# A change to a kernel

A Trainium2 kernel in raw Bass. Each change is traced through the code before it is run; then its result is given, and at the end why.

## The inputs

From the reference program:

~~~python
D_MODEL = 1024
BATCH = 1
SEQ = 256
DEPTH = 2
DEC_BATCH = 8
DEC_SEQ = 1
PAST_LEN = 2048
PAGE_SIZE = 128
N_MIXERS = 2
N_RWKV = (DEPTH + 1) // 2
N_MLA = DEPTH // 2
RW_HEAD = 64
RW_HEADS = D_MODEL // RW_HEAD
RW_DECAY_LORA = 64
RW_AAA_LORA = 64
RW_MV_LORA = 32
RW_GATE_LORA = 128
RW_GN_EPS = 64e-5
MLA_HEADS = 16
MLA_Q_LORA = 384
MLA_KV_LORA = 256
MLA_NOPE = 64
MLA_ROPE = 32
MLA_V = 64
MLA_SCALE = (MLA_NOPE + MLA_ROPE) ** -0.5
ROPE_THETA = 10000.0
Q_BLOCK = 128
PEER_HEADS = 8
PEER_N_KEYS = 128
PEER_N_EXPERTS = PEER_N_KEYS * PEER_N_KEYS
PEER_TOPK = 16
PEER_D_KEY = 256
PEER_BLOCK = 128
NORM_EPS = 1e-6
kernel_name = 'rwkv7_mla_peer_hybrid_step'
F32 = jnp.float32
~~~

The reference program's inputs, by name, type and shape:

~~~text
x_prompt: float32 [1, 256, 1024]
x_sample: float32 [8, 1, 1024]
cache_ckv: float32 [1, 160, 128, 256]
cache_kpe: float32 [1, 160, 128, 32]
page_table: int32 [8, 16]
state_wkv: float32 [1, 8, 16, 64, 64]
state_shift: float32 [1, 8, 1024]
norm_mix: float32 [2, 1024]
norm_ffn: float32 [2, 1024]
rw_mu: float32 [1, 6, 1024]
rw_w_in: float32 [1, 3, 1024, 1024]
rw_w0: float32 [1, 1024]
rw_w1: float32 [1, 1024, 64]
rw_w2: float32 [1, 64, 1024]
rw_a0: float32 [1, 1024]
rw_a1: float32 [1, 1024, 64]
rw_a2: float32 [1, 64, 1024]
rw_v0: float32 [0, 1024]
rw_v1: float32 [0, 1024, 32]
rw_v2: float32 [0, 32, 1024]
rw_g1: float32 [1, 1024, 128]
rw_g2: float32 [1, 128, 1024]
rw_k_k: float32 [1, 1024]
rw_k_a: float32 [1, 1024]
rw_r_k: float32 [1, 16, 64]
rw_ln_w: float32 [1, 1024]
rw_ln_b: float32 [1, 1024]
rw_w_out: float32 [1, 1024, 1024]
mla_w_in: float32 [1, 1024, 672]
mla_q_norm: float32 [1, 384]
mla_kv_norm: float32 [1, 256]
mla_w_qb: float32 [1, 384, 1536]
mla_w_kvb: float32 [1, 256, 2048]
mla_qn_nope: float32 [1, 64]
mla_qn_rope: float32 [1, 32]
mla_kn_nope: float32 [1, 64]
mla_kn_rope: float32 [1, 32]
mla_w_out: float32 [1, 1024, 1024]
peer_w_q: float32 [2, 1024, 2048]
peer_sub_keys: float32 [2, 2, 128, 128]
peer_u: float32 [2, 16384, 1024]
peer_v: float32 [2, 16384, 1024]
~~~

## The kernel

This version passes the check below. Parts that the changes do not touch are left out, as marked.

~~~python
from contextlib import ExitStack
import numpy as np
import concourse.bass as bass
from concourse import mybir
F32 = mybir.dt.float32
F32R = mybir.dt.float32r
BF16 = mybir.dt.bfloat16
I32 = mybir.dt.int32
U32 = mybir.dt.uint32
ALU = mybir.AluOpType
ACT = mybir.ActivationFunctionType
AX = mybir.AxisListType
P = 128
D = 1024
DC = D // P
NP_ = 256
NS = 8
T = NP_ + NS
HEADS = 16
CH = 64
NCH = NP_ // CH
QL, KVL, ROPE = 384, 256, 32
QC = QL // P
SCALE = (64 + 32) ** -0.5
EPS = 1e-6
GN_EPS = 64e-5
NPAGE = 16
PAGES = NS * NPAGE
POOL = (5 * PAGES + 3) // 4
NSLOT = 16
POOL_SLOTS = range(1, NSLOT - 1, 2)
PH = 8
TOPK = 16
TT = [(0, 128), (128, 128), (256, 8)]
NEG = -1e30
VERY_NEG = -3e38
RING = 8
TILES = {}
# ... lines 39 to 44 left out
NTILES = _n
assert NTILES % RING == 0
GR = 2
HALF = P // 2
NG = HALF // GR
OHT = 8
OHS = 3
VECS = ["norm_mix0", "norm_mix1", "norm_ffn0", "norm_ffn1", "mu0", "mu1", "mu2", "mu3", "mu4", "mu5",
        "w0", "a0", "k_k", "k_a", "r_k", "ln_w", "ln_b"]
VCOL = {n: i * DC for i, n in enumerate(VECS)}
# ... lines 55 to 57 left out
NV = VCOL["kn_rope"] + 1
CONSTS = ["ident", "ones", "bd64", "bd32", "rot", "iota", "stack", "half0", "half1", "quar0", "quar1", "quar2", "quar3"]
CCOL = {n: i * P for i, n in enumerate(CONSTS)}
CCOL["amask"] = len(CONSTS) * P
NCONST = (len(CONSTS) + 3) * P
WMASKS = ["strict", "incl"] + [f"level{i}" for i in range(6)]
# ... lines 64 to 93 left out
    def __init__(self, eng):
        self.eng, self.n = eng, {}
    def next(self, sem, k=1):
        v = self.n.get(id(sem), 0) + k
        self.n[id(sem)] = v
        self.eng.wait_ge(sem, v)
    def passed(self, sem, k):
        self.n[id(sem)] = self.n.get(id(sem), 0) + k
    def count(self, sem):
        return self.n.get(id(sem), 0)
def build(nc, x_t, shift_t, vecs, consts, wmasks, rope, wstream, sub_keys, mla_w, page_table, cache_t, cache_n,
          state, y_out, ckv_out, kpe_out, wkv_p_out, shift_out, wkv_s_out):
    ctx = ExitStack()
    with ctx:
        def sb(name, cols, dt=F32):
            return ctx.enter_context(nc.sbuf_tensor(name, [P, cols], dt))
        def sem(name):
            return ctx.enter_context(nc.semaphore(name))
        ARENA = 35240
# ... lines 113 to 124 left out
        ps = ctx.enter_context(nc.psum_tensor("ps", [P, 8, 512], F32))
        scr_in = nc.dram_tensor("scr_in", [6, NS, D], F32).ap()
        scr_y = nc.dram_tensor("scr_y", [NS, D], F32).ap()
        xT = xbuf[:, :].rearrange("p (c t) -> p c t", c=DC)
        xn = xnbuf[:, :].rearrange("p (c t) -> p c t", c=DC)
        def C(name, n=P):
            return cst[:, CCOL[name]:CCOL[name] + n]
        def V(name, i=0, n=1):
            return vec[:, VCOL[name] + i:VCOL[name] + i + n]
        def vb(name, n=T):
            return V(name, 0, DC).unsqueeze(2).broadcast_to([P, DC, n])
        def slot(n):
            s = n % RING
            return ring[:, s * D:(s + 1) * D].rearrange("p (c m) -> p c m", c=DC)
        top = [0]
        def A(cols, *dims):
            a = arena[:, top[0]:top[0] + cols]
            top[0] += cols
            assert top[0] <= ARENA, top[0]
            if len(dims) == 2:
                return a.rearrange("p (a b) -> p a b", b=dims[1])
            if len(dims) == 3:
                return a.rearrange("p (a b c) -> p a b c", b=dims[1], c=dims[2])
            return a
# ... lines 149 to 160 left out
        smp_row = A(6 * 64, 6, 64)
        shift_sb = lw[:, 0:DC * NS].rearrange("p (c b) -> p c b", c=DC)
        rw_top = top[0]
        def over(view, n, *dims):
            a = view.rearrange("p c t -> p (c t)")[:, 0:n]
            if len(dims) == 2:
                return a.rearrange("p (a b) -> p a b", b=dims[1])
            if len(dims) == 3:
                return a.rearrange("p (a b c) -> p a b c", b=dims[1], c=dims[2])
            return a
# ... lines 171 to 186 left out
        st_q = [k_t.rearrange("p c t -> p (c t)")[:, i * D:(i + 1) * D].rearrange("p (v k) -> p v k", v=16) for i in range(2)]
        vflat = hbuf
        st_tmp = vflat[:, 0:D].rearrange("p (v k) -> p v k", v=16)
        skk = rsb[:, 0:16]
        y_smp = rsb[:, 64:128]
# ... lines 192 to 194 left out
        G = arena[:, 0:HALF * T].rearrange("p (n t) -> p n t", n=HALF)
        split_at = HALF * T
        at = [arena_at + 4 * split_at]
        def halves(name, cols):
            a = nc.alloc_sbuf_tensor_at(name, [P, cols], F32R, offset=at[0])
            at[0] += 4 * cols
            assert at[0] <= arena_at + 4 * ARENA
            return a
# ... lines 203 to 208 left out
        PASSES = ((0, 0), (0, 1), (1, 0))
# ... lines 210 to 219 left out
        S = A(3 * 16 * P, 3, 16, P)
# ... lines 221 to 233 left out
        qb = [A(T), A(T)]
        key_of = lambda i, k, nt: i16f[0:nt, i].rearrange("p (h two) k -> p h two k", two=2)[:, :, k, :
                                                          ].unsqueeze(2).broadcast_to([nt, PH, TOPK, TOPK])
        eq_rows = lambda e, nt: e[0:nt].rearrange("p h (a b) -> p h a b", a=TOPK)
        EQ_JOBS = ((0, 0), (0, 1), (1, 0), (1, 1))
        idx = idxb[:, :].rearrange("p (k t) -> p k t", k=3)
# ... lines 240 to 268 left out
        NPG = PAGES * HEADS
        SN = A(2 * NPG, PAGES, 2 * HEADS)
        SS = A(NPG, PAGES, HEADS)
# ... lines 272 to 276 left out
        PR = rs8.rearrange("p c t -> p (c t)")[:, 0:NPG].rearrange("p (g h) -> p g h", h=HEADS)
# ... lines 278 to 287 left out
        ptab = ctx.enter_context(nc.sbuf_tensor("ptab", [1, PAGES], I32))
# ... lines 289 to 292 left out
        for_act = sem("for_act")
        for_dve = sem("for_dve")
        dve_step = sem("dve_step")
        act_step = sem("act_step")
        sq_ready = sem("sq_ready")
        rsq_in = sem("rsq_in")
        rsq_out = sem("rsq_out")
        xn_ready = sem("xn_ready")
        mix_ready = sem("mix_ready")
        lora_ready = sem("lora_ready")
        stat_ready = sem("stat_ready")
        proj_copied = sem("proj_copied")
        smp_ready = sem("smp_ready")
        smp_rows = sem("smp_rows")
        smp_out = sem("smp_out")
        smp_back = sem("smp_back")
        st_in = [sem(f"st_in{i}") for i in range(2)]
        st_done = sem("st_done")
        st_out = sem("st_out")
        ysm_out = sem("ysm_out")
        ysm_back = sem("ysm_back")
        ysm_T = sem("ysm_T")
        ld_scaled = sem("ld_scaled")
        cum_ready = sem("cum_ready")
        e_ready = sem("e_ready")
        ops_ready = sem("ops_ready")
        rows_act = sem("rows_act")
        rows_dve = sem("rows_dve")
        nt_ready = sem("nt_ready")
        lt_ready = sem("lt_ready")
        z_ready = sem("z_ready")
        x_ready = sem("x_ready")
        xt_ready = sem("xt_ready")
        rhs_ready = sem("rhs_ready")
        nwu_ready = sem("nwu_ready")
        ab_ready = sem("ab_ready")
        pair_done = sem("pair_done")
# ... lines 330 to 387 left out
        def page(eng, stream, at, dst, signal):
            phys = eng.value_load(ptab[0:1, bass.ds(at, 1)], min_val=0, max_val=POOL - 1)
            eng.dma_start(dst, stream[bass.ds(phys, 1), :, :].rearrange("o p n -> (o p) n")).then_inc(signal, 16)
        @block.sync
        def _(sp):
# ... lines 393 to 402 left out
            with sp.Fori(1, NTILES // RING) as rnd:
                for n in range(RING):
                    sp.wait_ge(tile_used, rnd * RING + (n + 1 - RING))
                    sp.dma_start(ring[:, n * D:(n + 1) * D],
                                 wstream[bass.ds(rnd * RING + n, 1), :, :].rearrange("o p n -> (o p) n")
                                 ).then_inc(slot_in[n], 16)
        @block.gpsimd
        def _(pool):
            w = Seen(pool)
            def gate_rows(layer):
                for j, (i, k) in enumerate(EQ_JOBS):
                    w.next(eq_made)
                    nc.gpsimd.tensor_tensor(eq_rows(eqs[j % 2], P), eq_rows(eqs[j % 2], P), key_of(i, k, P), ALU.mult
                                            ).then_inc(eq_keys, 1)
                for hf in range(2):
                    sets0 = (2 * layer + hf) * (T // OHT)
                    with pool.Fori(0, T // OHT // OHS) as it:
                        for st in range(OHS):
                            pool.wait_ge(oh2_made, it * OHS + (sets0 + st + 1))
                            nc.gpsimd.tensor_tensor(
                                oh2g[st][:, 2], oh2[st], idxh[:, 4, bass.ds(it * (OHT * OHS) + st * OHT, OHT)
                                                              ].unsqueeze(1).broadcast_to([P, HALF, OHT]), ALU.mult
                                ).then_inc(oh_ready, 1)
            w.next(xn_ready)
            pool.dma_start(shift_out, xn[:, :, NP_ - 1:T]).then_inc(shift_sent, 16)
            for g in range(3):
                pool.wait_ge(smp_rows, 4 * (g + 1))
                pool.dma_start(scr_in[2 * g:2 * g + 2].rearrange("j b n -> b j n"),
                               rows_sb[g].rearrange("b (j n) -> b j n", j=2)).then_inc(smp_out, 16)
            pool.wait_ge(smp_out, 48)
            for j in range(6):
                pool.dma_start(smp_row[:, j, :], scr_in[j].rearrange("b (h v) -> (b h) v", h=HEADS)
                               ).then_inc(smp_back, 16)
            pool.wait_ge(ops_ready, 1)
            for qd in range(4):
                if qd >= 2:
                    pool.wait_ge(st_out, 16 * (qd - 1))
                pool.dma_start(st_q[qd % 2].rearrange("p v k -> p (v k)"), state[:, qd * D:(qd + 1) * D]).then_inc(st_in[qd % 2], 16)
                if qd >= 1:
                    pool.wait_ge(st_done, qd)
                    pool.dma_start(wkv_s_out[:, (qd - 1) * D:qd * D],
                                   st_q[(qd - 1) % 2].rearrange("p v k -> p (v k)")).then_inc(st_out, 16)
            pool.wait_ge(st_done, 4)
            pool.dma_start(wkv_s_out[:, 3 * D:4 * D], st_q[1].rearrange("p v k -> p (v k)")).then_inc(st_out, 16)
            pool.dma_start(scr_y.rearrange("b (h v) -> (b h) v", h=HEADS), y_smp).then_inc(ysm_out, 16)
            pool.wait_ge(ysm_out, 16)
            pool.dma_start(rows_sb[0][:, 0:D], scr_y).then_inc(ysm_back, 16)
            pool.wait_ge(state_ready, NCH)
            pool.dma_start(wkv_p_out, Pst).then_inc(wkv_sent, 16)
            pool.wait_ge(st_out, 64)
            gate_rows(0)
            pool.wait_ge(x_added, 2)
            pool.dma_start(arena[:, 0:2 * 2 * D + DC * KVL], mla_w).then_inc(mla_in, 16)
            pool.dma_start(cs.rearrange("p a b -> p (a b)"), rope.rearrange("p a b -> p (a b)")).then_inc(mla_in, 16)
            pool.wait_ge(kp_ready, 1)
            pool.dma_start(ckv_out, ckv).then_inc(lat_sent, 16)
            pool.dma_start(kpe_out, kp[0:ROPE, :]).then_inc(lat_sent, 16)
            pool.wait_ge(qp_ready, 1)
            for n in range(4):
                page(pool, cache_t, n, cpT[n].rearrange("p a b -> p (a b)"), page_in[n])
# ... lines 463 to 480 left out
        def _(pe):
            w = Seen(pe)
            taken = [0] * 8
            def take(b, n=1):
                if taken[b]:
                    pe.wait_ge(bank_free[b], taken[b])
                taken[b] += n
            def tile(n):
                pe.wait_ge(slot_in[n % RING], 16 * (n // RING + 1))
                return slot(n)
            def mm(out, lhsT, rhs, start=True, stop=True, **kw):
                return nc.tensor.matmul(out, lhsT, rhs, start=start, stop=stop, **kw)
            def group_sums(src, n, lhsT):
                for i in range(n):
                    take(i)
                    mm(ps[:, i, 0:T], lhsT, src[:, i, :]).then_inc(for_dve, 1)
            def row_norm():
                w.next(sq_ready)
                take(0)
                for c in range(DC):
                    last = mm(ps[:, 0, 0:T], C("ones"), xn[:, c, :], c == 0, c == DC - 1)
                last.then_inc(for_dve, 1)
            def project(first, n, src, banks=(0, 1, 2, 3), kc=DC, rows=P):
                for o in range(n):
                    b = banks[o % len(banks)]
                    take(b)
                    wt = tile(first + o)
                    for c in range(kc):
                        last = mm(ps[0:rows, b, 0:T], wt[:, c, 0:rows], src[:, c, :], c == 0, c == kc - 1)
                    last.then_inc(tile_used, 1)
            def turn(out, src, rows=P):
                return nc.tensor.transpose(out, src, C("ident")[0:rows, 0:rows])
# ... lines 513 to 538 left out
            def experts(layer, hf):
# ... lines 540 to 542 left out
                with pe.Fori(0, T // OHT // OHS) as it:
                    for st in range(OHS):
                        pe.wait_ge(bank_free[st], it + free0[st])
                        pe.wait_ge(oh_ready, it * OHS + (sets0 + st + 1))
                        pe.wait_ge(oh1_made, it * OHS + (sets0 + st + 1))
                        for u in range(OHT):
                            for n in range(3):
# ... lines 550 to 557 left out
                def hidden(g, at, it=0):
                    for u in range(GR):
                        b = 2 * (g % 2) + u
                        pe.wait_ge(bank_free[b], it + (base[b] + g // 2))
                        pe.wait_ge(tile_used, it * 8 + (t0 + at + u + 1))
                        for c in range(DC):
                            for n, (i, j) in enumerate(PASSES):
                                last = mm(ps[:, b, 0:T], w_half[i][(at + u) % 4][:, c * P:(c + 1) * P],
                                          x_half[j][:, c, :], c + n == 0, c == DC - 1 and n == 2)
                        last.then_inc(for_act, 1)
                def outputs(g, at, it=0):
                    pe.wait_ge(h_ready, it * 2 + (k * NG + g + 1))
                    pe.wait_ge(tile_used, it * 8 + (t0 + at + GR))
                    for c in range(DC):
                        b = 4 + c % 4
                        pe.wait_ge(bank_free[b], it * 4 + (base[b] + 2 * g + c // 4))
                        for u in range(GR):
                            for n, (i, j) in enumerate(PASSES):
                                last = mm(ps[:, b, 0:T], w_half[i][(at + u) % 4][:, c * P:(c + 1) * P],
                                          h_half[j][:, g % 2 * GR + u, :], u + n == 0, u == GR - 1 and n == 2)
                        last.then_inc(for_dve, 1)
# ... lines 579 to 599 left out
            for name, src, rows in [("w2", lw, 64), ("a2", la, 64), ("g2", lg, 128)]:
                w.next(lora_ready)
                wt = tile(TILES[name])
                for o in range(DC):
                    take(o % 4)
                    last = mm(ps[:, o % 4, 0:T], wt[0:rows, o, :], src[0:rows, :])
                    last.then_inc(tile_used if o == DC - 1 else for_act, 1)
            w.next(stat_ready)
            group_sums(tmp_t, DC, C("bd64"))
# ... lines 609 to 619 left out
            for c in range(DC):
# ... lines 621 to 691 left out
                BK = BKrow.rearrange("p (i j h k) -> p i j h k", i=2, j=2, h=2)
# ... lines 693 to 857 left out
            with pe.Fori(0, NS // 2) as it:
                for r in range(2):
                    pe.wait_ge(bank_free[r], it + base[r])
                    for p in range(NPAGE):
                        n = r * NPAGE + p
                        pe.wait_ge(natp_in[n % NSLOT], it * (16 * 2 * NPAGE // NSLOT) + 16 * (n // NSLOT + 1))
                        pe.wait_ge(bank_free[2 + r], it + base[2 + r]) if p == 0 else None
                        for c in range(2):
                            last = mm(ps[:, 2 * c + r, 0:16], cpN[n % NSLOT][:, c * P:(c + 1) * P],
# ... lines 867 to 885 left out
        def _(dve):
            w = Seen(dve)
            v = nc.vector
            steps = [0]
            def own(ins):
                steps[0] += 1
                ins.then_inc(dve_step, 1)
                dve.wait_ge(dve_step, steps[0])
            def tell(*sems):
                for s in sems:
                    dve.sem_inc(s, 1)
            def tt(out, a, b, op):
                return v.tensor_tensor(out, a, b, op)
            def root(x):
                v.reciprocal(x, x).then_inc(rsq_in, 1)
                w.next(rsq_out)
            def row_norm(gain):
                rs = rsb[:, 0:T]
                w.next(for_dve)
                own(v.tensor_scalar(rs, ps[:, 0, 0:T], 1.0 / D, EPS, ALU.mult, ALU.add))
                tell(bank_free[0])
                root(rs)
                for c in range(DC):
                    last = v.scalar_tensor_tensor(xn[:, c, :], xT[:, c, :], V(gain, c), rs, ALU.mult, ALU.mult)
                last.then_inc(xn_ready, 1)
                w.next(xn_ready)
            def take_sums(n, op):
                for i in range(n):
                    w.next(for_dve)
                    own(op(i))
                    tell(bank_free[i])
            def residual(first):
                for o in range(DC):
                    dve.wait_ge(tile_used, first + o + 1)
                    own(tt(xT[:, o, :], ps[:, o % 4, 0:T], xT[:, o, :], ALU.add))
                    tell(bank_free[o % 4])
                tell(x_added)
# ... lines 923 to 936 left out
            def choose_head(h):
                top16([(v16[0:nt, i, 2 * h + k], i16u[0:nt, i, 2 * h + k], S[0:nt, i, 2 * h + k], S2[0:nt, 2 * i + k])
                       for i, (t0, nt) in enumerate(TT) for k in range(2)])
                for i, (t0, nt) in enumerate(TT):
                    shape = [nt, TOPK, TOPK]
                    last = tt(cand[0:nt, i].rearrange("p (a b) -> p a b", a=TOPK),
                              v16[0:nt, i, 2 * h].unsqueeze(2).broadcast_to(shape),
                              v16[0:nt, i, 2 * h + 1].unsqueeze(1).broadcast_to(shape), ALU.add)
                own(last)
                top16([(ts16[0:nt, i, h], posu[0:nt, i, h], cand[0:nt, i], cand2[0:nt, i])
                       for i, (t0, nt) in enumerate(TT)])
            def gates():
                for i, (t0, nt) in enumerate(TT):
                    own(v.tensor_copy(i16f[0:nt, i], i16u[0:nt, i]))
                    best, pos = ts16[0:nt, i], posu[0:nt, i].rearrange("p h k -> p (h k)")
                    own(v.tensor_copy(smax[0:nt, i], best[:, :, 0:1]))
                    tt(best, best, smax[0:nt, i].broadcast_to([nt, PH, TOPK]), ALU.subtract).then_inc(gate_in, 1)
                    v.tensor_scalar(abu[0:nt, i, 0, :], pos, 4, None, ALU.logical_shift_right)
                    own(v.tensor_scalar(abu[0:nt, i, 1, :], pos, 15, None, ALU.bitwise_and))
                    own(v.tensor_copy(abf[0:nt, i], abu[0:nt, i]))
                def one_hot(e, i, k, nt):
                    return tt(e[0:nt].rearrange("p h (a b) -> p (h a) b", a=TOPK),
                              abf[0:nt, i, k, :].unsqueeze(2).broadcast_to([nt, P, TOPK]),
                              C("iota")[0:nt, 0:TOPK].unsqueeze(1).broadcast_to([nt, P, TOPK]), ALU.is_equal)
                def take(e, i, k, nt):
                    own(v.tensor_reduce(sel[0:nt, i, k, :], e[0:nt].rearrange("p h (a b) -> p (h a) b", a=TOPK), AX.X,
                                        ALU.add))
                def start(j):
                    one_hot(eqs[j % 2], *EQ_JOBS[j], P).then_inc(eq_made, 1)
                def finish(j):
                    w.next(eq_keys)
                    take(eqs[j % 2], *EQ_JOBS[j], P)
                def sample(k):
                    own(one_hot(eqs[2], 2, k, NS))
                    own(tt(eq_rows(eqs[2], NS), eq_rows(eqs[2], NS), key_of(2, k, NS), ALU.mult))
                    take(eqs[2], 2, k, NS)
# ... lines 973 to 982 left out
                for i, (t0, nt) in enumerate(TT):
# ... lines 984 to 987 left out
                    tt(sel[0:nt, i, 2, :].rearrange("p (h k) -> p h k", h=PH), best,
                       sums.broadcast_to([nt, PH, TOPK]), ALU.mult).then_inc(sel_ready, 1)
                    w.next(sel_ready)
            def peer(layer):
# ... lines 992 to 1001 left out
                own(v.tensor_copy(idxh[:, 0:3, :], idx))
                own(tt(rest, idx[:, 2, :], idxh[:, 2, :], ALU.subtract))
                own(v.tensor_copy(idxh[:, 3, :], rest))
                own(tt(rest, rest, idxh[:, 3, :], ALU.subtract))
                v.tensor_copy(idxh[:, 4, :], rest)
                own(v.tensor_copy(keys8, C("iota").unsqueeze(2).broadcast_to([P, P, OHT])))
                tell(idx_ready)
                w.next(xhi_ready)
                own(tt(x_lo[:, :], xnbuf[:, :], x_hi[:, :].bitcast(F32), ALU.subtract))
                for hf in range(2):
                    experts(layer, hf)
                dve.wait_ge(bank_free[7], marks[2 * layer + 1][7] + 2 * NG)
                tell(x_added)
            def experts(layer, hf):
                k = 2 * layer + hf
                sets0 = k * (T // OHT) + OHS * k
                with dve.Fori(0, T // OHT // OHS) as it:
                    for st in range(OHS):
                        these = lambda lo, n: idxh[:, lo:lo + n, bass.ds(it * (OHT * OHS) + st * OHT, OHT)]
                        dve.wait_ge(oh_used, it * OHS + (sets0 + st + 1))
                        tt(oh2[st], keys8[:, hf * HALF:(hf + 1) * HALF, :], these(1, 1).broadcast_to([P, HALF, OHT]),
                           ALU.is_equal).then_inc(oh2_made, 1)
                        tt(oh1[st], keys8, these(0, 1).broadcast_to([P, P, OHT]), ALU.is_equal)
                        dve.wait_ge(oh2_made, it * OHS + (k * (T // OHT) + st + 1))
                        tt(oh2g[st][:, 0:2], oh2[st].unsqueeze(1).broadcast_to([P, 2, HALF, OHT]),
                           these(2, 2).unsqueeze(2).broadcast_to([P, 2, HALF, OHT]), ALU.mult).then_inc(oh1_made, 1)
                base = marks[k]
                for b in range(OHS):
                    dve.wait_ge(bank_free[b], base[b])
                t0 = TILES[f"peer{layer}"] + 2 * HALF * hf
                fd = for_dve_before[k] = w.count(for_dve)
                def lower(at, u, it=0):
                    n = t0 + at + u
                    dve.wait_ge(hi_ready, it * 8 + (k * 4 * NG + at + u + 1))
                    s4 = (at + u) % 4
                    tt(w_half[1][s4], slot(n).rearrange("p c m -> p (c m)"), w_half[0][s4].bitcast(F32),
                       ALU.subtract).then_inc(tile_used, 1)
                def gate(g, it=0):
                    for u in range(GR):
                        b = 2 * (g % 2) + u
                        dve.wait_ge(bank_free[b], it + (base[b] + g // 2 + 1))
                        last = tt(hg[:, b, :], hg[:, b, :],
                                  G[:, bass.ds(it * (2 * GR) + (g * GR + u), 1), :].rearrange("p o t -> p (o t)"),
                                  ALU.mult)
                    last.then_inc(gated, 1)
                def hidden_lower(g, it=0):
                    dve.wait_ge(hhi_ready, it * 2 + (k * NG + g + 1))
                    two = slice(g % 2 * GR, g % 2 * GR + GR)
                    tt(h_half[1][:, two, :], hg[:, two, :], h_half[0][:, two, :].bitcast(F32), ALU.subtract
                       ).then_inc(h_ready, 1)
                def add(g, chunks, it=0):
                    for c in chunks:
                        dve.wait_ge(for_dve, it * 16 + (fd + DC * g + c + 1))
                        tt(xT[:, c, :], ps[:, 4 + c % 4, 0:T], xT[:, c, :], ALU.add).then_inc(bank_free[4 + c % 4], 1)
                for at in (0, 2):
# ... lines 1057 to 1061 left out
                hidden_lower(0)
                with dve.Fori(0, NG // 2 - 1) as it:
                    for g in range(2):
                        add(g, (0,), it)
                        gate(g + 1, it)
                        add(g, (1, 2), it)
                        lower(4 * g + 6, 0, it)
                        add(g, (3, 4), it)
                        lower(4 * g + 6, 1, it)
                        add(g, (5,), it)
                        hidden_lower(g + 1, it)
                        add(g, (6, 7), it)
                        lower(4 * g + 8, 0, it)
                        lower(4 * g + 8, 1, it)
                add(NG - 2, range(4))
                gate(NG - 1)
                add(NG - 2, range(4, 8))
                hidden_lower(NG - 1)
                lower(4 * NG - 2, 0)
                lower(4 * NG - 2, 1)
                add(NG - 1, range(8))
                w.passed(for_dve, DC * NG)
            def sample_quarter(qd):
                st = st_q[qd % 2]
                rr, kr, vr_, kkr, br, dr = (smp_row[:, j, :] for j in range(6))
                row = lambda x: x.unsqueeze(1).broadcast_to([P, 16, 64])
                col = lambda x: x.unsqueeze(2).broadcast_to([P, 16, 64])
                dve.wait_ge(st_in[qd % 2], 16 * (qd // 2 + 1))
                own(tt(st_tmp, st, row(kkr), ALU.mult))
                own(v.tensor_reduce(skk, st_tmp, AX.X, ALU.add))
                own(tt(st, st, row(dr), ALU.mult))
                own(tt(st_tmp, col(skk), row(br), ALU.mult))
                own(tt(st, st, st_tmp, ALU.subtract))
                own(tt(st_tmp, col(vr_[:, 16 * qd:16 * qd + 16]), row(kr), ALU.mult))
                own(tt(st, st, st_tmp, ALU.add))
                own(tt(st_tmp, st, row(rr), ALU.mult))
                v.tensor_reduce(y_smp[:, 16 * qd:16 * qd + 16], st_tmp, AX.X, ALU.add).then_inc(st_done, 1)
                w.next(st_done)
            dve.wait_ge(consts_in, 16 * 7)
            row_norm("norm_mix0")
            tt(xx[:, :, 1:NP_], xn[:, :, 0:NP_ - 1], xn[:, :, 1:NP_], ALU.subtract)
            v.tensor_scalar(xx[:, :, 0:1], xn[:, :, 0:1], -1.0, None, ALU.mult)
            own(tt(xx[:, :, NP_:T], shift_sb, xn[:, :, NP_:T], ALU.subtract))
            users = [TILES["r"] + 8, TILES["k"] + 8, TILES["v"] + 8, TILES["w1"] + 1, TILES["a1"] + 1]
            for m, mu in enumerate([0, 2, 3, 1, 4, 5]):
                if m >= 2:
                    dve.wait_ge(tile_used, users[m - 2])
                for c in range(DC):
                    last = v.scalar_tensor_tensor(mix[m % 2][:, c, :], xx[:, c, :], V(f"mu{mu}", c), xn[:, c, :],
                                                  ALU.mult, ALU.add)
                last.then_inc(mix_ready, 1)
            w.next(proj_copied)
            v.tensor_scalar(ld_t, ld_t, -float(np.exp(-0.5)), None, ALU.mult).then_inc(ld_scaled, 1)
            own(tt(kk_t, k_t, vb("k_k"), ALU.mult))
            tt(tmp_t, kk_t, kk_t, ALU.mult).then_inc(stat_ready, 1)
            own(v.scalar_tensor_tensor(bon_t, a_t, -1.0, vb("k_a"), ALU.add, ALU.mult))
            own(v.scalar_tensor_tensor(k_t, bon_t, 1.0, k_t, ALU.add, ALU.mult))
            take_sums(DC, lambda i: v.tensor_scalar(bon_t[:, i, :], ps[:, i, 0:T], 1e-24, None, ALU.max))
            root(bon_t)
            own(tt(kk_t, kk_t, bon_t, ALU.mult))
# ... lines 1122 to 1129 left out
            src = ld_t[:, :, 0:NP_]
            for lev in range(6):
                n = 1 << lev
                dst = cum[lev % 2]
                s4 = src.rearrange("p c (g t) -> p c g t", t=CH)
                d4 = dst.rearrange("p c (g t) -> p c g t", t=CH)
                v.tensor_copy(d4[:, :, :, 0:n], s4[:, :, :, 0:n])
                own(tt(d4[:, :, :, n:CH], s4[:, :, :, n:CH], s4[:, :, :, 0:CH - n], ALU.add))
                src = dst
            take_sums(DC, lambda i: tt(bon_t[:, i, :], ps[:, i, 0:T], v_t[:, i, :], ALU.mult))
            tt(Kb, cum[1], ld_t[:, :, 0:NP_], ALU.subtract).then_inc(cum_ready, 1)
            w.next(e_ready)
            own(v.tensor_copy(lam, Rb.rearrange("p c (g t) -> p c g t", t=CH)[:, :, :, CH - 1]))
            tt(Rb, Rb, r_t[:, :, 0:NP_], ALU.mult)
            tt(Kb, Kb, kk_t[:, :, 0:NP_], ALU.mult)
            own(tt(kb, Bb, k_t[:, :, 0:NP_], ALU.mult))
            tt(Bb, Bb, a_t[:, :, 0:NP_], ALU.mult).then_inc(ops_ready, 1)
            w.next(ops_ready)
            dve.wait_ge(smp_back, 16 * 6)
            def mask(m):
                return wm[:, m, :].unsqueeze(1).broadcast_to([P, 4, P])
            def mask2(m):
                return wm[:, m, :].unsqueeze(1).unsqueeze(1).broadcast_to([P, 2, 2, P])
            for c in range(DC):
                w.next(for_dve)
                own(v.tensor_copy(BKrow, ps[:, 1, :]))
                tell(rows_dve, bank_free[1])
                w.next(for_dve, 2)
                two = lambda x: x.rearrange("p (h n) -> p h n", h=2)
                own(v.tensor_copy(two(LT), ps[:, 2:4, 0:256]))
                hj = lambda x: x.rearrange("p (h j n) -> p h j n", h=2, j=2)
                hp = lambda x: x.rearrange("p h (j n) -> p h j n", j=2)
                tt(q4(NTl[0]), q4(LT), mask(2), ALU.mult).then_inc(nt_ready, 1)
                own(tt(hj(MTm), hp(ps[:, 2:4, 256:512]), mask2(0), ALU.mult))
                tell(bank_free[2], bank_free[3])
                tt(q4(NTl[1]), q4(LT), mask(3), ALU.mult).then_inc(nt_ready, 1)
                w.next(for_dve, 2)
                own(tt(hj(ArbT), hp(ps[:, 4:6, 0:256]), mask2(1), ALU.mult))
                own(tt(hj(ArkT), hp(ps[:, 4:6, 256:512]), mask2(1), ALU.mult))
                tell(ab_ready, bank_free[4], bank_free[5])
                for lev in range(6):
                    w.next(for_dve)
                    own(v.tensor_copy(XTs, ps[:, 3, :]))
                    tell(xt_ready)
                    if lev + 2 < 6:
                        tt(q4(NTl[lev % 2]), q4(LT), mask(2 + lev + 2), ALU.mult).then_inc(nt_ready, 1)
                tell(bank_free[3])
                if c % 2 == 1:
                    sample_quarter(c // 2)
                w.next(for_dve)
                own(tt(Rb[:, c, :], ps[:, 1, 0:NP_], Rb[:, c, :], ALU.add))
                own(v.tensor_copy(y_t[:, c, 0:NP_], ps[:, 4, 0:NP_]))
                for half in range(2):
                    pick = lambda x: x.rearrange("p (j f) k -> p j f k", f=2)[:, :, half, :]
                    own(tt(pick(ETi[:, c]), ps[:, 5 + half, 0:P].rearrange("p (j k) -> p j k", j=2),
                           C("stack")[:, 0:64].unsqueeze(1).broadcast_to([P, 2, 64]), ALU.add))
                    own(v.tensor_copy(pick(Hk[:, c]), ps[:, 5 + half, 256:256 + P].rearrange("p (j k) -> p j k", j=2)))
                tell(bank_free[1], bank_free[4], bank_free[5], bank_free[6], pair_done)
            lamb = lambda cc, rows=slice(0, P): lam[rows, :, cc].unsqueeze(2).broadcast_to([rows.stop - rows.start, DC, 64])
            tt(Pst, Hk[:, :, 0, :], lamb(0), ALU.mult).then_inc(state_ready, 1)
            w.next(state_ready)
            for cc in range(1, NCH):
                cols = slice(cc * 64, cc * 64 + 64)
                for h in range(2):
                    w.next(for_dve)
                    pr = slice(64 * h, 64 * h + 64)
                    own(tt(y_t[pr, :, cols], ps[pr, h, :].rearrange("p (c v) -> p c v", c=DC), y_t[pr, :, cols], ALU.add))
# ... lines 1197 to 1206 left out
            tell(bank_free[4], stat_ready)
            take_sums(DC, lambda i: v.scalar_tensor_tensor(y_t[:, i, :], ps[:, i, 0:T], -1.0 / 64, y_t[:, i, :],
                                                           ALU.mult, ALU.add))
            tt(tmp_t, y_t, y_t, ALU.mult).then_inc(stat_ready, 1)
            take_sums(DC, lambda i: v.tensor_scalar(kk_t[:, i, :], ps[:, i, 0:T], 1.0 / 64, GN_EPS, ALU.mult, ALU.add))
            root(kk_t)
            own(tt(y_t, y_t, kk_t, ALU.mult))
# ... lines 1214 to 1231 left out
            tell(lat_ready)
            dve.wait_ge(mla_in, 32)
            w.next(for_dve)
            own(tt(sqb[:, 0, :], ps[:, 3, 0:T], cs[:, 1, :], ALU.mult))
# ... lines 1236 to 1240 left out
            for x, n, gain, size in ((qn, DC, "qn_nope", 64), (kn, DC, "kn_nope", 64), (qr, 4, "qn_rope", 32)):
                tt(sqb[:, 0:n, :], x, x, ALU.mult).then_inc(stat_ready, 1)
                take_sums(n, lambda i: v.tensor_scalar(rs8[:, i, :], ps[:, i, 0:T], 1.0 / size, EPS, ALU.mult, ALU.add))
                root(rs8[:, 0:n, :])
                own(v.scalar_tensor_tensor(x, x, V(gain), rs8[:, 0:n, :], ALU.mult, ALU.mult))
            tell(heads_ready)
            both = lambda x: x.unsqueeze(1).broadcast_to([P, 4, T])
            take_sums(4, lambda i: tt(sqb[:, i, :], ps[:, i, 0:T], cs[:, 1, :], ALU.mult))
            own(tt(qr, qr, both(cs[:, 0, :]), ALU.mult))
            own(tt(qr, qr, sqb[:, 0:4, :], ALU.add))
            tell(heads_ready)
            def masked_query(h):
                s = h % 2
                v.tensor_scalar(qm[s][:, 0, :], qn[:, h // 2, 0:NP_], C(f"half{h % 2}", 1), None, ALU.mult)
                v.tensor_scalar(qm[s][:, 1, :], qr[:, h // 4, 0:NP_], C(f"quar{h % 4}", 1), None, ALU.mult
                                ).then_inc(qm_ready, 1)
# ... lines 1257 to 1300 left out
            def page_lower(n, it=0):
                dve.wait_ge(pghi_ready, it * 4 + (n + 1))
                tt(pg_half[1][:, n % 4], cpT[n % 4][:, 0:2, :], pg_half[0][:, n % 4].bitcast(F32), ALU.subtract
                   ).then_inc(pg_ready, 1)
            def page_sums(n, it):
                b = 2 * (n % 2)
                at = it * 4 + n
                dve.wait_ge(bank_free[b], it * 2 + (base[b] + n // 2 + 1))
                v.tensor_reduce(SS[:, bass.ds(at, 1), :].rearrange("p o h -> p (o h)"),
                                sqp[n % 2].rearrange("p (h d) -> p h d", h=HEADS), AX.X, ALU.add).then_inc(sqp_used, 1)
                dve.wait_ge(page_used, it * 4 + (n + 1))
                v.tensor_copy(SN[:, bass.ds(at, 1), :].rearrange("p o h -> p (o h)"), ps[:, 4 + n % 2, 0:32]
                              ).then_inc(bank_free[4 + n % 2], 1)
# ... lines 1314 to 1319 left out
            for n in range(4):
                if n < 2:
                    page_lower(n + 2, PAGES // 4 - 1)
                page_sums(n, PAGES // 4 - 1)
            dve.wait_ge(bank_free[5], base[5] + PAGES // 2)
            own(v.tensor_scalar(SS, SS, 1.0 / 64, EPS, ALU.mult, ALU.add))
            root(SS)
# ... lines 1327 to 1350 left out
            with dve.Fori(0, NS // 2) as it:
                for r in range(2):
                    dve.wait_ge(natp_used, it * 32 + 16 * (r + 1))
                    for c in range(2):
                        v.tensor_copy(accT[:, c, bass.ds(it * 2 + r, 1), :].rearrange("p o h -> p (o h)"),
# ... lines 1356 to 1372 left out
        def _(act):
            w = Seen(act)
            steps = [0]
            def own(ins):
                steps[0] += 1
                ins.then_inc(act_step, 1)
                act.wait_ge(act_step, steps[0])
            def fn(out, in_, func=ACT.Copy, **kw):
                return nc.scalar.activation(out, in_, func, **kw)
            def tell(*sems):
                for s in sems:
                    act.sem_inc(s, 1)
            def row_norm():
                fn(xnbuf[:, :], xbuf[:, :], ACT.Square).then_inc(sq_ready, 1)
                root(rsb[:, 0:T])
            def root(x):
                w.next(rsq_in)
                fn(x, x, ACT.Sqrt).then_inc(rsq_out, 1)
# ... lines 1391 to 1416 left out
            def experts(layer, hf):
                k = 2 * layer + hf
                sets0 = k * (T // OHT) + OHS * (k + 1)
                with act.Fori(0, T // OHT // OHS) as it:
                    for st in range(OHS):
                        act.wait_ge(oh_used, it * OHS + (sets0 + st + 1))
                        fn(G[:, :, bass.ds(it * (OHT * OHS) + st * OHT, OHT)],
                           ps[:, st, :].rearrange("p (t n) -> p n t", t=OHT)).then_inc(bank_free[st], 1)
                t0 = TILES[f"peer{layer}"] + 2 * HALF * hf
                fa, fd = w.count(for_act), for_dve_before[k]
                def upper(at, it=0):
                    for u in range(GR):
                        n = t0 + at + u
                        act.wait_ge(slot_in[n % RING], it * 16 + 16 * (n // RING + 1))
                        fn(w_half[0][(at + u) % 4], slot(n).rearrange("p c m -> p (c m)")).then_inc(hi_ready, 1)
                def gelu(g, it=0):
                    for u in range(GR):
                        act.wait_ge(for_act, it * 4 + (fa + 2 * g + u + 1))
                        b = 2 * (g % 2) + u
                        fn(hg[:, b, :], ps[:, b, 0:T], ACT.Gelu_apprx_tanh).then_inc(bank_free[b], 1)
                def hidden_upper(g, it=0):
                    act.wait_ge(gated, it * 2 + (k * NG + g + 1))
                    two = slice(g % 2 * GR, g % 2 * GR + GR)
                    fn(h_half[0][:, two, :], hg[:, two, :]).then_inc(hhi_ready, 1)
# ... lines 1441 to 1571 left out
            def page_upper(n, it=0):
                act.wait_ge(page_in[n % 4], it * 16 + 16 * (n // 4 + 1))
                fn(pg_half[0][:, n % 4], cpT[n % 4][:, 0:2, :]).then_inc(pghi_ready, 1)
            def squares(n, it):
                b = 2 * (n % 2)
                act.wait_ge(for_act, it * 4 + (fa + n + 1))
                act.wait_ge(sqp_used, it * 4 + (n + 1))
                fn(sqp[n % 2].rearrange("p (a n) -> p a n", a=2), ps[:, b:b + 2, :], ACT.Square
                   ).then_inc(bank_free[b], 1)
# ... lines 1581 to 1602 left out
def kernel(**inputs):
# ... lines 1604 to 1607 left out
    def chunks(x):
        return con(x.T.reshape(DC, P, -1).transpose(1, 0, 2))
    def tiles(wt, cols=P):
        k, m = wt.shape
        out = np.zeros((m // cols, P, DC, P), np.float32)
        out[:, :, :k // P, :cols] = wt.reshape(k // P, P, m // cols, cols).transpose(2, 1, 0, 3)
        return out.reshape(-1, P, D)
    def hidden_rows(wt):
        out = np.zeros((1, P, D), np.float32)
        out[0, :wt.shape[0]] = wt
        return out
    def experts(u, vt):
        ut = u.reshape(P, P, DC, P).transpose(1, 3, 2, 0).reshape(P, P, D)
        vt = vt.reshape(P, P, D).transpose(1, 0, 2)
        out = []
        for lo in (0, HALF):
            out.append(ut[lo:lo + GR])
            for g in range(lo + GR, lo + HALF, GR):
                out += [ut[g:g + GR], vt[g - GR:g]]
            out.append(vt[lo + HALF - GR:lo + HALF])
        return out
# ... lines 1629 to 1637 left out
    for n, rep in (("mla_qn_nope", 2), ("mla_qn_rope", 4), ("mla_kn_nope", 2), ("mla_kn_rope", 4)):
        vecs.append(np.tile(f[n][0], rep)[:, None])
# ... lines 1640 to 1642 left out
    w_in = np.concatenate([w_in[:, :QL + KVL], np.tile(w_in[:, QL + KVL:], (1, 4))], 1)
# ... lines 1644 to 1660 left out
    cache_t = con(np.concatenate([ckv_pool.transpose(0, 2, 1).reshape(POOL, 2, P, P).transpose(0, 2, 1, 3),
                                  np.tile(f["cache_kpe"][0].transpose(0, 2, 1), (1, 4, 1))[:, :, None, :]], 2)
                  ).reshape(POOL, P, 3 * P)
    state = con(f["state_wkv"][0].reshape(P, 64 * 64))
    page_table = con(f["page_table"].reshape(1, PAGES))
    ins = {"x_t": x_t.reshape(P, -1), "shift_t": shift_t, "vecs": vecs, "consts": consts, "wmasks": wmasks,
           "rope": rope, "wstream": wstream, "sub_keys": sub_keys, "mla_w": mla_w, "page_table": page_table,
           "cache_t": cache_t, "cache_n": con(ckv_pool), "state": state}
# ... lines 1669 to 1672 left out
    for n, a in ins.items():
        arrays[f"in_{n}"] = a
        args.append(nc.dram_tensor(f"in_{n}", a.shape, mybir.dt.from_np(a.dtype), kind="ExternalInput").ap())
    for n, shape in outs.items():
        args.append(nc.dram_tensor(f"out_{n}", shape, F32, kind="ExternalOutput").ap())
# ... lines 1678 to 1690 left out
~~~

## The check

Each version is built for the chip and then run in the instruction-level simulator with its race detector on. The run must end, and the outputs must be finite and agree with the reference within bounds. A version can fail by a data race, a semaphore race, a deadlock, NaN or inf, wrong values, a read of memory that it has not written, or a refusal by the build. The simulator fills memory that was never written with NaN and refuses most reads of bytes that still belong to an earlier tile.

## Change 1, to the kernel above

~~~diff
--- before.py
+++ after.py
@@ -308,6 +308,10 @@
         smp_back = sem("smp_back")
         st_in = [sem(f"st_in{i}") for i in range(2)]
         st_done = sem("st_done")
+        st_step = sem("st_step")
+        st_kk = sem("st_kk")
+        st_sum = sem("st_sum")
+        st_rr = sem("st_rr")
         st_out = sem("st_out")
         ysm_out = sem("ysm_out")
         ysm_back = sem("ysm_back")
@@ -434,14 +438,42 @@
                 pool.dma_start(smp_row[:, j, :], scr_in[j].rearrange("b (h v) -> (b h) v", h=HEADS)
                                ).then_inc(smp_back, 16)
             pool.wait_ge(ops_ready, 1)
-            for qd in range(4):
-                if qd >= 2:
-                    pool.wait_ge(st_out, 16 * (qd - 1))
-                pool.dma_start(st_q[qd % 2].rearrange("p v k -> p (v k)"), state[:, qd * D:(qd + 1) * D]).then_inc(st_in[qd % 2], 16)
+            pool.wait_ge(smp_back, 16 * 6)
+            steps = [0]
+            def own(ins):
+                steps[0] += 1
+                ins.then_inc(st_step, 1)
+                pool.wait_ge(st_step, steps[0])
+            def sample_quarter(qd):
+                st = st_q[qd % 2]
+                rr, kr, vr_, kkr, br, dr = (smp_row[:, j, :] for j in range(6))
+                row = lambda x: x.unsqueeze(1).broadcast_to([P, 16, 64])
+                col = lambda x: x.unsqueeze(2).broadcast_to([P, 16, 64])
+                g = nc.gpsimd
+                pool.wait_ge(st_in[qd % 2], 16 * (qd // 2 + 1))
                 if qd >= 1:
                     pool.wait_ge(st_done, qd)
-                    pool.dma_start(wkv_s_out[:, (qd - 1) * D:qd * D],
-                                   st_q[(qd - 1) % 2].rearrange("p v k -> p (v k)")).then_inc(st_out, 16)
+                g.tensor_tensor(st_tmp, st, row(kkr), ALU.mult).then_inc(st_kk, 1)
+                own(g.tensor_tensor(st, st, row(dr), ALU.mult))
+                pool.wait_ge(st_sum, qd + 1)
+                own(g.tensor_tensor(st_tmp, col(skk), row(br), ALU.mult))
+                own(g.tensor_tensor(st, st, st_tmp, ALU.subtract))
+                own(g.tensor_tensor(st_tmp, col(vr_[:, 16 * qd:16 * qd + 16]), row(kr), ALU.mult))
+                own(g.tensor_tensor(st, st, st_tmp, ALU.add))
+                g.tensor_tensor(st_tmp, st, row(rr), ALU.mult).then_inc(st_rr, 1)
+            def state_in(qd):
+                pool.dma_start(st_q[qd % 2].rearrange("p v k -> p (v k)"), state[:, qd * D:(qd + 1) * D]).then_inc(st_in[qd % 2], 16)
+            state_in(0)
+            state_in(1)
+            for qd in range(4):
+                sample_quarter(qd)
+                pool.wait_ge(st_rr, qd + 1)
+                if qd < 3:
+                    pool.dma_start(wkv_s_out[:, qd * D:(qd + 1) * D],
+                                   st_q[qd % 2].rearrange("p v k -> p (v k)")).then_inc(st_out, 16)
+                if 1 <= qd <= 2:
+                    pool.wait_ge(st_out, 16 * qd)
+                    state_in(qd + 1)
             pool.wait_ge(st_done, 4)
             pool.dma_start(wkv_s_out[:, 3 * D:4 * D], st_q[1].rearrange("p v k -> p (v k)")).then_inc(st_out, 16)
             pool.dma_start(scr_y.rearrange("b (h v) -> (b h) v", h=HEADS), y_smp).then_inc(ysm_out, 16)
@@ -1081,22 +1113,14 @@
                 lower(4 * NG - 2, 1)
                 add(NG - 1, range(8))
                 w.passed(for_dve, DC * NG)
-            def sample_quarter(qd):
-                st = st_q[qd % 2]
-                rr, kr, vr_, kkr, br, dr = (smp_row[:, j, :] for j in range(6))
-                row = lambda x: x.unsqueeze(1).broadcast_to([P, 16, 64])
-                col = lambda x: x.unsqueeze(2).broadcast_to([P, 16, 64])
-                dve.wait_ge(st_in[qd % 2], 16 * (qd // 2 + 1))
-                own(tt(st_tmp, st, row(kkr), ALU.mult))
-                own(v.tensor_reduce(skk, st_tmp, AX.X, ALU.add))
-                own(tt(st, st, row(dr), ALU.mult))
-                own(tt(st_tmp, col(skk), row(br), ALU.mult))
-                own(tt(st, st, st_tmp, ALU.subtract))
-                own(tt(st_tmp, col(vr_[:, 16 * qd:16 * qd + 16]), row(kr), ALU.mult))
-                own(tt(st, st, st_tmp, ALU.add))
-                own(tt(st_tmp, st, row(rr), ALU.mult))
-                v.tensor_reduce(y_smp[:, 16 * qd:16 * qd + 16], st_tmp, AX.X, ALU.add).then_inc(st_done, 1)
-                w.next(st_done)
+            def sample_sums(c):
+                qd = c // 2
+                if c % 2 == 0:
+                    w.next(st_kk)
+                    v.tensor_reduce(skk, st_tmp, AX.X, ALU.add).then_inc(st_sum, 1)
+                else:
+                    w.next(st_rr)
+                    v.tensor_reduce(y_smp[:, 16 * qd:16 * qd + 16], st_tmp, AX.X, ALU.add).then_inc(st_done, 1)
             dve.wait_ge(consts_in, 16 * 7)
             row_norm("norm_mix0")
             tt(xx[:, :, 1:NP_], xn[:, :, 0:NP_ - 1], xn[:, :, 1:NP_], ALU.subtract)
@@ -1145,7 +1169,6 @@
             own(tt(kb, Bb, k_t[:, :, 0:NP_], ALU.mult))
             tt(Bb, Bb, a_t[:, :, 0:NP_], ALU.mult).then_inc(ops_ready, 1)
             w.next(ops_ready)
-            dve.wait_ge(smp_back, 16 * 6)
             def mask(m):
                 return wm[:, m, :].unsqueeze(1).broadcast_to([P, 4, P])
             def mask2(m):
@@ -1174,8 +1197,7 @@
                     if lev + 2 < 6:
                         tt(q4(NTl[lev % 2]), q4(LT), mask(2 + lev + 2), ALU.mult).then_inc(nt_ready, 1)
                 tell(bank_free[3])
-                if c % 2 == 1:
-                    sample_quarter(c // 2)
+                sample_sums(c)
                 w.next(for_dve)
                 own(tt(Rb[:, c, :], ps[:, 1, 0:NP_], Rb[:, c, :], ALU.add))
                 own(v.tensor_copy(y_t[:, c, 0:NP_], ps[:, 4, 0:NP_]))
~~~

### Trace

1. The diff, hunk by hunk.
 - Semaphores: `st_step`, `st_kk`, `st_sum` and `st_rr` are added.
 - Pool: a wait `smp_back >= 96`, a Pool `own` on `st_step`, a Pool `sample_quarter` over `st_q`, `st_tmp`, `skk` and `smp_row`, a helper `state_in`, and a new order of state loads (`st_in[0/1]`) and stores (`st_out`).
 - DVE: the old `sample_quarter` goes. `sample_sums(c)` keeps two reductions, `st_tmp` to `skk` and `st_tmp` to `y_smp`.
 - DVE: the wait `smp_back >= 96` before the pair loop goes.
 - DVE: the pair loop calls `sample_sums(c)` at every c from 0 to 7.

2. Operand legality on Pool. `st_q` lies in `k_t`, `st_tmp` in `hbuf`, `skk` in `rsb`, and `smp_row` in the arena, all SBUF. The Trainium skill's PSUM page bars GpSimd from PSUM, and no new Pool operand is there. Shapes are [P,16,64] throughout: `row(kkr)` repeats a 64-wide row 16 times, `col(skk)` repeats 16 values 64 times, and `vr_[:, 16*qd:16*qd+16]` ends at 64 for qd=3. Multiply with broadcast already runs on Pool in `gate_rows`. Nothing illegal shows.

3. Could Pool and DVE wait on each other for ever?
 - c=0: DVE waits `st_kk >= 1`. Pool needs `ops_ready`, `smp_back` 96 and `st_in[0] >= 16`; DVE has already given `ops_ready`. Pool posts `st_kk`=1, multiplies by dr (`st_step`=1), then waits `st_sum >= 1`, which DVE posts at c=0.
 - c=1: DVE waits `st_rr >= 1`. Pool's remaining four owned operations bring `st_step` to 5, then `st_rr`=1. DVE posts `st_done`=1.
 - c=2: DVE waits `st_kk >= 2`. Pool needs `st_in[1] >= 16` and `st_done >= 1`, both supplied.
 - c=4: `st_kk >= 3` needs `st_in[0] >= 32`, from `state_in(2)` issued after quarter 1, and `st_done >= 2` from c=3.
 - c=7: `st_rr >= 4`, then `st_done`=4, which releases the final Pool wait.
 No cycle; `st_step` ends at 5*4 = 20 and the `steps` counter matches it.

4. Handovers of `st_tmp` and `skk`. Is `st_tmp` overwritten while DVE still sums it? Pool's overwrite with `col(skk)*row(br)` follows `pool.wait_ge(st_sum, qd + 1)`, posted by the reduction that read it. The first multiply of quarter qd follows `pool.wait_ge(st_done, qd)`, posted by the second reduction. For `skk`, DVE writes quarter 1's value after `st_kk`=2, which Pool posts after owning the read of quarter 0's value. The dropped `w.next(st_done)` and the unowned reductions leave DVE with no reader of its own results here; Pool reads `y_smp` only after `st_done >= 4`.

5. Adjacent Pool operations with no wait: `st_tmp <- st*row(kkr)`, then `own(... st, st, row(dr) ...)`. The second writes `st`, which the first reads. The warning in the Trainium skill's GPSIMD page concerns partitions that a different core wrote. Here all operands keep their partitions, and by that page each core begins N+1 after finishing its share of N, so on the chip the read should precede the write; the page does not say whether the race detector credits that. Every read-after-write pair has an `own` between, including the step from dr to the subtraction.

6. The moved first write of `st_tmp`. It used to come on DVE at c=1; it now comes on Pool after `ops_ready`, possibly before c=0 ends. Does another engine still use `hbuf`? Its other aliases lie in left-out lines, so this cannot be decided. In the printed DVE lines of c=0 no name other than `st_tmp` is tied to `hbuf`.

7. The removed DVE wait on `smp_back`. It guarded the old DVE reads of `smp_row`, which are now on Pool behind Pool's own wait. It also placed DVE's c=0 writes (`BKrow`, `LT`, `MTm` and so on) after the stores that read `rows_sb`. Whether `rows_sb` shares bytes with those buffers is in left-out lines. This stays open and carries only some weight for B.

8. State stores and loads, counted by hand on `st_out`.
 - Old order: before `state_in` for qd=2 the wait was `st_out >= 16`, with only store 0 issued. Store 1 was issued later. For qd=3 the wait was 32, with only stores 0 and 1 issued. Each wait equalled everything outstanding.
 - New order, qd=0: after `st_rr >= 1`, store 0 is issued from `st_q[0]`, +16. No wait on `st_out` follows, since `1 <= qd` is false.
 - qd=1: after `st_rr >= 2`, store 1 is issued from `st_q[1]`, +16. Only then does `pool.wait_ge(st_out, 16 * qd)` wait for 16. Up to 32 increments can be arriving.
 - Next, `state_in(2)` overwrites `st_q[0]`, the source of store 0.

9. Does anything order store 0's completion before store 1's issue? Between them Pool waits on `st_done >= 1`, `st_in[1] >= 16`, `st_step`, `st_sum` and `st_rr`. The loads were issued before store 0, and the rest are compute counters. None says that store 0 has completed. A long stretch of arithmetic lies between, which makes it likely in time but is no semaphore order.

10. Does being on one Pool queue help? The Trainium skill's DMA page says that 16 engines finish independently, each posting its own +1, and that two DMAs in flight on one semaphore can let a wait for the first pass on increments from the second. It asks for one semaphore per in-flight slot. So 15 increments of store 0 and one of store 1 can meet the wait for 16.

11. A middle trip, qd=2: store 2 is issued, then the wait is for 32 out of a possible 48, guarding `state_in(3)` into `st_q[1]` against store 1. Same shape. At the last trip qd=3 there is no load, and the later `pool.wait_ge(st_out, 64)` equals all four stores, so that one is sound. The loads are also sound: `st_in[qd % 2]` is split by parity, with 16 and then 32 on each and one load in flight per semaphore.

12. Weighing. The handovers between Pool and DVE hold and no deadlock appears. The certain structural fault is `wait_ge(st_out, 16 * qd)` issued after a second store on the same semaphore: increments of store 1 can meet a wait meant for store 0, on every schedule as far as declared order goes. It is first met at the end of quarter 1. The overwrite of `st_q[0]` by `state_in(2)` stands behind the ambiguous wait. Undecided overlaps in left-out lines (`rows_sb`, `hbuf`) could bring a data race earlier. The forecast is that the check rejects this version with a semaphore race on `st_out`.

Verdict before the run: it fails with a semaphore race (chance of passing: 12 in 100).

### Result

The version failed with a semaphore race.

~~~text
SemaphoreRace: Pool (I-217) waits for semaphore $141 st_out >= 16, which can be met by Pool (I-198) (incremented it to 16) and also by Pool (I-215) (incremented it to 32): on hardware the wait may pass after either.
~~~

## Trying a fix

Step 8 found it, and steps 9 to 11 complete it: I-198 is store 0 (`st_out` to 16), I-215 store 1 (to 32), and I-217 the `wait_ge(st_out, 16 * qd)` at qd=1. The wait must precede store qd, which also mends qd=2.

~~~diff
--- before.py
+++ after.py
@@ -469,9 +469,10 @@
                 sample_quarter(qd)
                 pool.wait_ge(st_rr, qd + 1)
+                if 1 <= qd <= 2:
+                    pool.wait_ge(st_out, 16 * qd)
                 if qd < 3:
                     pool.dma_start(wkv_s_out[:, qd * D:(qd + 1) * D],
                                    st_q[qd % 2].rearrange("p v k -> p (v k)")).then_inc(st_out, 16)
                 if 1 <= qd <= 2:
-                    pool.wait_ge(st_out, 16 * qd)
                     state_in(qd + 1)
             pool.wait_ge(st_done, 4)
~~~

Stores 0 to qd-1 are then the only increments issued before each wait, so 16 and 32 are exact, and `state_in(qd + 1)` still follows completion of the store that reads its buffer. The final wait for 64 counts all four. No cycle arises, since a store needs nothing later. The remaining risk is a hidden data race through `hbuf` or `rows_sb`, whose other uses are partly left out. Chance of passing: 80 in 100.

The patched version passed the check.

The run confirms the cause and the patch for the simulator; the version was not run on a chip. The patch cures the fault: each wait now counts every store issued before it. Moving the wait is not the only possible cure, though the try says that it must precede store qd: a store semaphore for each buffer, as `st_in` has, would also make the wait exact after store qd; that form was not run. It gives up the overlap of store 0 with store 1 and of store 1 with store 2, while stores 2 and 3 may still overlap under the final wait for 64. The rest of the change stands, and no other printed place needs mending.

## Why change 1 failed

Between equal DMA increments such as these, one that a wait does not count is safe only when it is ordered after the wait or after the increments that the wait counted. Store 1 has neither order: it is issued before the wait, and nothing makes it wait for store 0. By the Trainium skill's DMA page, the increments of two DMAs in flight on one semaphore can then fill the count together. Before the change each `16 * (qd - 1)` wait ran before the next store was issued. Within one ring the write of `state_in(2)` would come after store 0's read, but nothing is ordered across engines. On a chip, only if the two reached the same bytes through different engines could `state_in(2)` overwrite `st_q[0]` while store 0 still reads it; here both move the same 128 partitions on one queue, split alike by the DMA page.

The trace in hindsight. The forecast was right. Step 8 decided it by counting 32 possible increments against a wait for 16, and steps 9 and 10 closed it. Step 11's 32 out of 48 recounts correctly, as do the 20 `st_step` increments in step 3. Steps 6 and 7 rested on left-out lines (other aliases of `hbuf`, the bytes of `rows_sb`). The patched version keeps the early Pool write of `st_tmp` and still lacks the DVE wait on `smp_back`, so its pass settles both doubts for the simulator only. Step 9's remark that the arithmetic makes completion likely was rightly given no weight as an order.

To carry over. When DMA stores and the waits that free their buffers are reordered on one queue, count at each wait the increments already issued on that semaphore: if a later store can supply part of the awaited value, the wait does not prove that the earlier store finished.
